# A change to a kernel

A Trainium2 kernel in raw Bass. Each change is traced through the code before it is run; then its result is given, and at the end why.

## The inputs

From the reference program:

~~~python
D_MODEL = 1024
BATCH = 1
SEQ = 512
DEPTH = 1
D_MIX = D_MODEL
D_ATTN = D_MIX // 2
N_ATTN_HEADS = 8
HEAD_DIM = D_ATTN // N_ATTN_HEADS
D_CONV = D_MIX - D_ATTN
CONV_WIDTH = 31
Q_BLOCK = 128
D_IN_PROJ = 3 * D_ATTN + N_ATTN_HEADS + 2 * D_CONV
N_KEYS = 128
N_EXPERTS = N_KEYS * N_KEYS
PEER_HEADS = 8
PEER_QUERY_DIM = 256
PEER_HALF = PEER_QUERY_DIM // 2
PEER_TOPK = 16
PEER_CHUNK = 128
D_PLE = 256
EPS = 1e-6
LN_EPS = 1e-5
kernel_name = "hymba_fox_conformer_peer_layer"
_drawn_inputs = setup_inputs
def setup_inputs(seed: int = 0) -> dict:
    key = jax.random.key(seed)
    ks = jax.random.split(key, 24)
    f32 = jnp.float32
    nrm = lambda k, shape, sc: jax.random.normal(k, shape, f32) * sc
    gain = lambda k, shape: 1.0 + 0.05 * jax.random.normal(k, shape, f32)
    L = DEPTH
    return {
        "x": nrm(ks[0], (BATCH, SEQ, D_MODEL), 1.0),
        "p": nrm(ks[1], (DEPTH, BATCH, SEQ, D_PLE), 1.0),
        "ln_mix": gain(ks[2], (L, D_MODEL)),
        "w_in": nrm(ks[3], (L, D_MODEL, D_IN_PROJ), D_MODEL ** -0.5),
        "b_fgate": 2.0 + 0.5 * jax.random.normal(ks[4], (L, N_ATTN_HEADS), f32),
        "q_norm": gain(ks[5], (L, HEAD_DIM)),
        "k_norm": gain(ks[6], (L, HEAD_DIM)),
        "conv_w": nrm(ks[7], (L, CONV_WIDTH, 1, D_CONV), CONV_WIDTH ** -0.5),
        "conv_b": nrm(ks[8], (L, D_CONV), 0.02),
        "conv_ln_g": gain(ks[9], (L, D_CONV)),
        "conv_ln_b": nrm(ks[10], (L, D_CONV), 0.02),
        "attn_out_norm": gain(ks[11], (L, D_ATTN)),
        "conv_out_norm": gain(ks[12], (L, D_CONV)),
        "w_out": nrm(ks[13], (L, D_MIX, D_MODEL), D_MIX ** -0.5),
        "ln_ffn": gain(ks[14], (L, D_MODEL)),
        "w_peer_q": nrm(ks[15], (L, D_MODEL, PEER_HEADS * PEER_QUERY_DIM), D_MODEL ** -0.5),
        "sub_keys1": nrm(ks[16], (L, N_KEYS, PEER_HALF), PEER_HALF ** -0.5),
        "sub_keys2": nrm(ks[17], (L, N_KEYS, PEER_HALF), PEER_HALF ** -0.5),
        "expert_u": nrm(ks[18], (L, N_EXPERTS, D_MODEL), D_MODEL ** -0.5),
        "expert_v": nrm(ks[19], (L, N_EXPERTS, D_MODEL), PEER_HEADS ** -0.5),
        "ln_pl": gain(ks[20], (L, D_MODEL)),
        "w_pl_gate": nrm(ks[21], (L, D_MODEL, D_MODEL), D_MODEL ** -0.5),
        "w_pl_proj": nrm(ks[22], (L, D_PLE, D_MODEL), D_PLE ** -0.5),
    }
def setup_inputs(seed=0):
    import zlib
    import numpy as np
    out = dict(_drawn_inputs(seed))
    spreads = {}
    factors = {'conv_ln_b': 3.472, 'ln_pl': 8.0}
    for name, (base, spread) in spreads.items():
        noise = np.random.default_rng([zlib.crc32(name.encode()), seed]).standard_normal(out[name].shape)
        drawn = base * np.exp(spread * noise) if base else spread * noise
        out[name] = __import__('jax').numpy.asarray(drawn.astype(out[name].dtype))
    for name, factor in factors.items():
        out[name] = (out[name] * factor).astype(out[name].dtype)
    return out
~~~

## The kernel

This version passes the check below. Parts that the changes do not touch are left out, as marked.

~~~python
from contextlib import ExitStack
import concourse.bass as bass
from concourse import mybir
from concourse.alu_op_type import AluOpType as ALU
F32, F32R, BF16, U32 = mybir.dt.float32, mybir.dt.float32r, mybir.dt.bfloat16, mybir.dt.uint32
ACT = mybir.ActivationFunctionType
AX = mybir.AxisListType
P = 128
D = 1024
S = 512
TT = S // P
KC = D // P
DA = 512
CC = DA // P
H = 8
DH = DA // H
CW = 31
PH = 8
TOP = 16
NK = 128
PLE = 256
EPS, LN_EPS = 1e-6, 1e-5
NEG = -1e38
PROJ = 0
GLU = PROJ + PLE // P
FG = GLU + 2 * CC
QK = FG + 1
VV = QK + 2 * CC
WO = VV + CC
# ... lines 30 to 41 left out
UNITS = P // 8
C_LNMIX, C_LNFFN, C_LNPL, C_YG = 0, KC, 2 * KC, 3 * KC
C_QN = 4 * KC
C_KN = C_QN + 1
C_BF = C_KN + 1
# ... lines 47 to 52 stand in the diff
    ctx = ExitStack()
    with ctx:
        def sb(name, shape, dt=F32):
            return ctx.enter_context(nc.sbuf_tensor(name, shape, dt))
        def sem(name):
            return ctx.enter_context(nc.semaphore(name))
# ... lines 59 to 66 left out
        ident = sb("ident", [P, P])
        iota = sb("iota", [P, P])
        epsc = sb("epsc", [P, 2])
# ... lines 70 to 74 left out
        diag = sb("diag", [P, TT, 2, P])
        xf = sb("xf", [P, 2, S])
        junk = sb("junk", [P, D])
        ps = ctx.enter_context(nc.psum_tensor("ps", [P, 8, S], F32))
        front = ctx.enter_context(ExitStack())
# ... lines 80 to 92 stand in the diff
        bn = fb("bn", [P, TT, 6])
        mv = fb("mv", [P, TT, 2])
        lsd = fb("lsd", [P, TT])
        lrs = fb("lrs", [P, TT])
        with ExitStack() as only_projection:
            def ob(name, shape, dt=F32):
                return only_projection.enter_context(nc.sbuf_tensor(name, shape, dt))
            p_raw = ob("p_raw", [P, PLE // P, S])
            p_hi = ob("p_hi", [P, PLE // P, S], F32R)
            p_lo = ob("p_lo", [P, PLE // P, S], F32R)
        qk = fb("qk", [P, 2 * CC, S])
        with ExitStack() as before_attention:
            def ob(name, shape, dt=F32):
# ... lines 106 to 122 stand in the diff
            return peer.enter_context(nc.sbuf_tensor(name, shape, dt))
        kT = eb("kT", [P, 2, NK])
        qp = eb("qp", [P, 2, S])
        hout = eb("hout", [P, RING, S])
# ... lines 127 to 168 left out
        p_in, col_in, row_in, key_in = (sem(n) for n in ("p_in", "col_in", "row_in", "key_in"))
        x_in = [sem(f"x_in{t}") for t in range(TT)]
        w_in = [sem(f"w_in{i}") for i in range(RING)]
        consts = sem("consts")
        qgain_done = sem("qgain_done")
        hi_done, lo_done = sem("hi_done"), sem("lo_done")
        mm_done = sem("mm_done")
        p_hi_done, p_lo_done = sem("p_hi_done"), sem("p_lo_done")
        pp_act, pp_dve = sem("pp_act"), sem("pp_dve")
        NORMS = ("x", "y", "h1", "h2")
        sq_done = {n: sem("sq_" + n) for n in NORMS}
        ms_done = {n: sem("ms_" + n) for n in NORMS}
        sd_done = {n: sem("sd_" + n) for n in NORMS}
        rs_done = {n: sem("rs_" + n) for n in NORMS}
        diag_done = {n: sem("diag_" + n) for n in NORMS}
        tr_done = {n: sem("tr_" + n) for n in NORMS}
        xf_done = {n: sem("xf_" + n) for n in NORMS}
# ... lines 186 to 200 stand in the diff
        h_stored = [sem(f"h_stored{i}") for i in range(RING)]
        st_done, st_used, rt_a, vd_done, vexp_done, egb_done = (
            sem(n) for n in ("st_done", "st_used", "routing_steps", "vd_done", "vexp_done", "egb_done"))
        egs_done, eg_tr, egT_done, ghi_done, glo_done = (
            sem(n) for n in ("egs_done", "eg_tr", "egT_done", "ghi_done", "glo_done"))
        oh_done, g_mm, g_out = (sem(n) for n in ("oh_done", "g_mm", "g_out"))
        g_stored = [sem("g_stored0"), sem("g_stored1")]
        hq_in, gq_in = [sem("hq_in0"), sem("hq_in1")], [sem("gq_in0"), sem("gq_in1")]
        zero_done, acc_open = sem("zero_done"), sem("acc_open")
        cf_done, chi_done, clo_done = sem("cf_done"), sem("chi_done"), sem("clo_done")
        sg_done, sgp_pre, ov_done = sem("sg_done"), sem("sgp_pre"), sem("ov_done")
        out_done = [sem(f"out_done{i}") for i in range(4)]
# ... lines 213 to 216 left out
        def split_hi(act, s, g=None):
# ... lines 218 to 222 left out
            act.activation(whi[:, slot(s)], raw[:, slot(s)], ACT.Copy).then_inc(hi_done, 1)
        def split_lo(dve, s, g=None):
# ... lines 225 to 227 left out
            dve.tensor_tensor(wlo[:, slot(s)], raw[:, slot(s)], whi[:, slot(s)], ALU.subtract).then_inc(lo_done, 1)
        def u_tile(pe, s, bank, g=None):
# ... lines 230 to 232 left out
            for k in range(KC):
                pe.matmul(ps[:, bank], wl[:, k], ahi[:, k], start=(k == 0), stop=False)
                pe.matmul(ps[:, bank], wh[:, k], alo[:, k], start=False, stop=False)
                last = pe.matmul(ps[:, bank], wh[:, k], ahi[:, k], start=False, stop=(k == KC - 1))
            last.then_inc(mm_done, 1)
        def v_tile(pe, s, a_hi, a_lo, first, final, g=None):
            wait(pe, lo_done, s + 1, g)
            for t in range(TT):
                tok = slice(t * P, (t + 1) * P)
                for n, (a, w) in enumerate(((a_lo, whi), (a_hi, wlo), (a_hi, whi))):
                    for half in range(2):
                        last = pe.matmul(ps[:, 2 * t + half], a[:, tok], w[:, slot(s), half * S:(half + 1) * S],
                                         start=(first and n == 0), stop=(final and n == 2))
            last.then_inc(mm_done, 1)
        def norm_src(name, t, g):
            if name == "y":
                return (att, yc)[g][:, t]
# ... lines 250 to 254 left out
        def norm_act_squares(act, name, t):
            n = NORMS.index(name)
            for g in range(groups(name)):
                act.activation(junk[:, g * width(name):(g + 1) * width(name)], norm_src(name, t, g), ACT.Square,
                               accum_out=ss[:, n, t, g:g + 1]).then_inc(sq_done[name], 1)
        def norm_act_root(act, name, t):
            n, G = NORMS.index(name), groups(name)
            act.wait_ge(ms_done[name], t + 1)
            act.activation(sd[:, n, t, :G], ms[:, n, t, :G], ACT.Sqrt).then_inc(sd_done[name], 1)
        def norm_dve_mean(dve, name, t):
            n, G = NORMS.index(name), groups(name)
            dve.wait_ge(sq_done[name], G * (t + 1))
            dve.tensor_scalar(ms[:, n, t, :G], ss[:, n, t, :G], 1.0 / width(name), EPS, ALU.mult,
                              ALU.add).then_inc(ms_done[name], 1)
        def norm_dve_diag(dve, name, t):
            n, G = NORMS.index(name), groups(name)
            dve.wait_ge(sd_done[name], t + 1)
            dve.reciprocal(rs[:, n, t, :G], sd[:, n, t, :G]).then_inc(rs_done[name], 1)
            dve.wait_ge(rs_done[name], t + 1)
            for g in range(G):
                dve.tensor_scalar(diag[:, t, g], ident[:], rs[:, n, t, g:g + 1], None,
                                  ALU.mult).then_inc(diag_done[name], 1)
        def norm_pe(pe, name, t):
            G = groups(name)
            for b in range(2):
                g = b if G == 2 else 0
                pe.wait_ge(diag_done[name], G * t + g + 1)
                for c in range(4):
                    col = c if G == 2 else 4 * b + c
                    last = pe.matmul(ps[:, 2 * t + b, c * P:(c + 1) * P],
                                     norm_src(name, t, g)[:, col * P:(col + 1) * P], diag[:, t, g],
                                     start=True, stop=True)
                last.then_inc(tr_done[name], 1)
# ... lines 288 to 290 left out
        def norm_dve_gain(dve, name, n):
# ... lines 292 to 296 left out
            dve.tensor_tensor(xf[:, n % 2].rearrange("p (c t) -> p c t", c=4),
                              ps[:, n].rearrange("p (c t) -> p c t", c=4),
                              colc[:, g0:g0 + 4].unsqueeze(2).broadcast_to([P, 4, P]),
                              ALU.mult).then_inc(xf_done[name], 1)
        def norm_act_hi(act, name, n):
            act.wait_ge(xf_done[name], n + 1)
            act.activation(norm_dst(ahi, n // 2, n % 2), xf[:, n % 2].rearrange("p (c t) -> p c t", c=4),
                           ACT.Copy).then_inc(nhi_done[name], 1)
        def norm_dve_lo(dve, name, n):
            dve.wait_ge(nhi_done[name], n + 1)
            dve.tensor_tensor(norm_dst(alo, n // 2, n % 2), xf[:, n % 2].rearrange("p (c t) -> p c t", c=4),
                              norm_dst(ahi, n // 2, n % 2), ALU.subtract).then_inc(nlo_done[name], 1)
        def norm_dve_split(dve, name):
            for n in range(2 * TT + 1):
                if n < 2 * TT:
# ... lines 312 to 317 stand in the diff
                return []
            at = [0, 1, 2][(j - 4) % 3] + 4 * ((j - 4) // 3)
            return [at, at + 1] if (j - 4) % 3 == 2 else [at]
        block = ctx.enter_context(nc.Block())
        @block.sync
        def _(sp):
# ... lines 324 to 335 left out
            sp.dma_start(lnrows[:], rows).then_inc(row_in, 16)
# ... lines 337 to 374 left out
                t, half = n // 2, n % 2
                sp.wait_ge(ov_done, n + 1)
                sp.dma_start(out[t * P:(t + 1) * P, half * S:(half + 1) * S], ov[:, n % 4]).then_inc(out_done[n % 4], 16)
            for i in range(4):
# ... lines 379 to 413 stand in the diff
                               ACT.Copy).then_inc(vt_done, 1)
            act.wait_ge(p_in, 16)
            act.activation(p_hi[:], p_raw[:], ACT.Copy).then_inc(p_hi_done, 1)
            for s in range(2):
# ... lines 418 to 428 left out
            for b in range(4):
                act.activation(pp[:, b // 2, (b % 2) * S:(b % 2 + 1) * S], ps[:, b], ACT.Copy).then_inc(pp_act, 1)
            for s in range(RING, GLU + LEAD):
# ... lines 432 to 435 left out
            act.wait_ge(consts, N_CONSTS)
            for s in range(GLU, WO):
                split_hi(act, s + LEAD)
                if s < FG:
                    if (s - GLU) % 2 == 0:
                        c = (s - GLU) // 2
# ... lines 442 to 444 left out
                        act.activation(sig[:, c % 2], ps[:, 0], ACT.Sigmoid).then_inc(sig_done, 1)
                elif s == FG:
                    act.wait_ge(mm_done, s + 1)
                    act.activation(fz[:, 0], ps[0:H, 0], ACT.Identity,
                                   bias=colc[0:H, C_BF:C_BF + 1]).then_inc(f_act, 1)
                    act.wait_ge(f_act, 1)
                    act.activation(fz[:, 1], fz[:, 0], ACT.Abs).then_inc(f_act, 1)
                    act.wait_ge(f_act, 2)
                    act.activation(fz[:, 2], fz[:, 1], ACT.Exp, scale=-1.0).then_inc(f_act, 1)
                    act.wait_ge(f_act, 3)
                    act.activation(fz[:, 3], fz[:, 2], ACT.Ln, bias=1.0).then_inc(f_act, 1)
                elif s < VV:
                    n = s - QK
                    act.wait_ge(mm_done, s + 1)
# ... lines 459 to 475 stand in the diff
                    act.activation(vT[:, n % 2], ps[:, s % 2], ACT.Copy).then_inc(vT_done, 1)
# ... lines 477 to 499 stand in the diff
                norm_act_squares(act, "y", t)
            for t in range(TT):
                norm_act_root(act, "y", t)
            act.wait_ge(mm_done, WO)
# ... lines 504 to 516 left out
            for s in range(PQ, EU + 1):
                n = s - PQ
                if s < EU:
# ... lines 520 to 523 left out
                    act.activation(qp[:, n % 2], ps[:, s % 2], ACT.Copy).then_inc(u_free, 1)
                if n >= 1:
                    act.wait_ge(sc_mm, n)
                    act.activation(sc[:, :, (n - 1) * NK:n * NK],
                                   ps[:, 2 + (n - 1) % 2].rearrange("p (t k) -> p t k", t=TT),
                                   ACT.Copy).then_inc(sc_done, 1)
# ... lines 530 to 536 left out
            def routing_turn(it, g=None):
                if it >= 1:
                    wait(act, st_used, it, g, 1)
                act.activation(st[:], sc[:, turn(it, g, 1)].rearrange("p (h k) -> p h k", k=NK),
                               ACT.Copy).then_inc(st_done, 1)
# ... lines 542 to 545 left out
                act.activation(vd[:], vd[:], ACT.Exp).then_inc(vexp_done, 1)
# ... lines 547 to 614 left out
            for n in range(2 * TT):
                if n >= 2:
                    act.wait_ge(ov_done, n - 1)
                act.activation(sg[:, n % 2], ps[:, n], ACT.Sigmoid).then_inc(sg_done, 1)
        @block.vector
        def _(dve):
            dve.wait_ge(p_hi_done, 1)
            dve.tensor_tensor(p_lo[:], p_raw[:], p_hi[:], ALU.subtract).then_inc(p_lo_done, 1)
# ... lines 623 to 626 left out
            dve.wait_ge(consts, N_CONSTS)
# ... lines 628 to 634 left out
            for s in range(RING, GLU + LEAD):
                split_lo(dve, s)
            dve.wait_ge(col_in, 16)
            dve.tensor_scalar(qgain[:], colc[:, C_QN:C_QN + 1], DH ** -0.5, None, ALU.mult).then_inc(qgain_done, 1)
            norm_dve_split(dve, "x")
            conv = [0]
            def conv_taps(count, channels):
                for _ in range(count):
                    n = conv[0]
                    if n >= channels * CW:
                        return
                    conv[0] += 1
                    c, w = n // CW, n % CW
                    src = glu[:, c, w:w + S]
                    tap = colc[:, C_CW + c * CW + w:C_CW + c * CW + w + 1]
                    if w == 0:
                        dve.wait_ge(glu_done, c + 1)
                        dve.tensor_scalar(cy[:, c], src, tap, colc[:, C_CB + c:C_CB + c + 1], ALU.mult,
                                          ALU.add).then_inc(conv_done, 1)
                    else:
# ... lines 655 to 670 stand in the diff
                if s < FG and (s - GLU) % 2 == 1:
                    c = (s - GLU) // 2
                    dve.wait_ge(mm_done, s + 1)
                    dve.wait_ge(sig_done, c + 1)
                    dve.tensor_tensor(glu[:, c, CW - 1:], ps[:, 1], sig[:, c % 2], ALU.mult).then_inc(glu_done, 1)
                if s == FG + 1:
                    dve.wait_ge(f_act, 4)
                    dve.scalar_tensor_tensor(fz[:, 1], fz[:, 0], 0.0, fz[:, 3], ALU.min,
                                             ALU.subtract).then_inc(negf_done, 1)
# ... lines 680 to 709 stand in the diff
                    n = (q + 1) * P
# ... lines 711 to 744 stand in the diff
                norm_dve_diag(dve, "y", t)
            norm_dve_split(dve, "y")
            for s in range(WO, WO + KC):
                split_lo(dve, s + LEAD)
            dve.wait_ge(mm_done, WO + KC)
            for t in range(TT):
                dve.tensor_tensor(xs[:, t].rearrange("p (b n) -> p b n", b=2), ps[:, 2 * t:2 * t + 2],
                                  xs[:, t].rearrange("p (b n) -> p b n", b=2), ALU.add).then_inc(h1_done, 1)
# ... lines 753 to 760 left out
            def routing_turn(it, g=None):
                n = [0]
                def step(ins):
                    n[0] += 1
                    ins.then_inc(rt_a, 1)
                    return n[0]
                def need(k):
                    dve.wait_ge(rt_a, k)
                def top16(top_at, idx_at, src, rest):
                    k = [step(dve.max(top_at(r)[:, 0:8], src(r))) for r in range(len(rest))]
                    need(k[-1])
                    k = [step(dve.match_replace(rest[r], top_at(r)[:, 0:8], src(r), NEG)) for r in range(len(rest))]
                    for r in range(len(rest)):
                        step(dve.max_index(idx_at(r)[:, 0:8], top_at(r)[:, 0:8], src(r)))
                    need(k[-1])
                    k = [step(dve.max(top_at(r)[:, 8:16], rest[r])) for r in range(len(rest))]
                    need(k[-1])
                    for r in range(len(rest)):
                        last = step(dve.max_index(idx_at(r)[:, 8:16], top_at(r)[:, 8:16], rest[r]))
                    return last
                def candidates(h0):
                    shape = [P, PH // 2, TOP, TOP]
                    return step(dve.tensor_tensor(
                        cand[:], v16[:, h0:h0 + 4, 0].unsqueeze(3).broadcast_to(shape),
                        v16[:, h0:h0 + 4, 1].unsqueeze(2).broadcast_to(shape), ALU.add))
                def resolve(h0):
                    hs = slice(h0, h0 + 4)
                    shape = [P, PH // 2, TOP, TOP]
                    step(dve.tensor_scalar(ab[:, 0, hs], ic[:, hs], 4, None, ALU.logical_shift_right))
                    k = step(dve.tensor_scalar(ab[:, 1, hs], ic[:, hs], 15, None, ALU.bitwise_and))
                    need(k)
                    k = step(dve.tensor_copy(abf[:, :, hs], ab[:, :, hs]))
# ... lines 793 to 808 left out
                for j in range(STEP):
                    split_lo(dve, EU + it * STEP + j + LEAD, g)
                    if j < PH:
                        last = top16(lambda r: v16[:, j, r], lambda r: i16[:, j, r], lambda r: st[:, 2 * j + r],
# ... lines 813 to 816 left out
                    else:
# ... lines 818 to 822 left out
                        last = top16(lambda r: vs[:, h], lambda r: ic[:, h],
# ... lines 824 to 828 left out
                        if h % 4 == 3:
                            need(last)
                            last = resolve(h - 3)
# ... lines 832 to 844 left out
            def gate_turn(it, g=None):
                for j in range(STEP):
# ... lines 847 to 851 left out
                    for u in units(j):
# ... lines 853 to 855 left out
                        for i in range(8):
# ... lines 857 to 860 left out
                            last = dve.tensor_scalar(oh1l[:, u % 2, i], iota[:], egT[:, 0, t], glo[:, t],
# ... lines 862 to 870 left out
            def coef_make(m, g=None):
# ... lines 872 to 880 left out
                dve.tensor_tensor(cf[:, m % 2].rearrange("p (c t) -> p c t", c=S // CHUNK), a, w,
                                  ALU.mult).then_inc(cf_done, 1)
            def coef_lo(m, g=None):
# ... lines 884 to 886 left out
                dve.tensor_tensor(clo[:, m % 4], cf[:, m % 2], chi[:, m % 4], ALU.subtract).then_inc(clo_done, 1)
# ... lines 888 to 903 left out
            for t in range(TT):
                dve.tensor_tensor(xs[:, t].rearrange("p (b n) -> p b n", b=2), ps[:, 2 * t:2 * t + 2],
                                  xs[:, t].rearrange("p (b n) -> p b n", b=2), ALU.add).then_inc(h2_done, 1)
# ... lines 907 to 913 left out
            for n in range(2 * TT):
                t, half = n // 2, n % 2
                part = slice(half * S, (half + 1) * S)
                dve.wait_ge(sg_done, n + 1)
                dve.tensor_tensor(sg[:, n % 2], sg[:, n % 2], pp[:, t, part], ALU.mult).then_inc(sgp_pre, 1)
# ... lines 919 to 921 left out
                dve.tensor_tensor(ov[:, n % 4], sg[:, n % 2], xs[:, t, part], ALU.add).then_inc(ov_done, 1)
        @block.tensor
        def _(pe):
            pe.wait_ge(p_lo_done, 1)
            for s in range(PROJ, GLU):
                v_tile(pe, s, p_hi[:, s - PROJ], p_lo[:, s - PROJ], s == PROJ, s == GLU - 1)
            pe.wait_ge(pp_act, 4)
            pe.wait_ge(pp_dve, 4)
            for t in range(TT):
                norm_pe(pe, "x", t)
# ... lines 932 to 940 stand in the diff
                    pe.wait_ge(vt_done, n - 1)
                for t in range(TT):
                    last = pe.transpose(ps[:, 4 + n % 2, t * P:(t + 1) * P], vT[:, n % 2, t * P:(t + 1) * P], ident[:])
                last.then_inc(v_tr, 1)
            def bank_wait(s):
                p = s - 2
                if p < GLU:
                    return
                if p < FG:
                    c = (p - GLU) // 2
                    pe.wait_ge(glu_done if (p - GLU) % 2 else sig_done, c + 1)
                elif p == FG:
                    pe.wait_ge(f_act, 1)
                elif p < VV:
                    pe.wait_ge(qkraw_done, p - QK + 1)
                else:
                    pe.wait_ge(vT_done, p - VV + 1)
            for s in range(GLU, WO):
                bank_wait(s)
# ... lines 960 to 967 stand in the diff
                n, rows_h = (q + 1) * P, slice((h % 2) * DH, (h % 2 + 1) * DH)
                bank = ps[:, 2 + i % 2]
                if i >= 2:
# ... lines 971 to 978 stand in the diff
                if i >= 2:
                    pe.wait_ge(pT_done, i - 1)
                for k in range(q + 1):
                    last = pe.transpose(ps[:, 4 + i % 2, k * P:(k + 1) * P], pr[:, i % 3, k * P:(k + 1) * P], ident[:])
                last.then_inc(pT_tr, 1)
# ... lines 984 to 997 stand in the diff
                    att_logits(i)
                if 1 <= i <= len(HEADS):
# ... lines 1000 to 1013 stand in the diff
            for s in range(WO, PQ):
                v_tile(pe, s, ahi[:, s - WO], alo[:, s - WO], s == WO, s == PQ - 1)
            for t in range(TT):
                norm_pe(pe, "h1", t)
            pe.wait_ge(nlo_done["h1"], 2 * TT)
            pe.wait_ge(key_in, 16)
            for s in range(PQ, EU + 1):
# ... lines 1021 to 1025 left out
                if n >= 1:
# ... lines 1027 to 1030 left out
                    for t in range(TT):
                        last = pe.matmul(ps[:, 2 + m % 2, t * NK:(t + 1) * NK], qp[:, m % 2, t * P:(t + 1) * P],
                                         kT[:, m % 2], start=True, stop=True)
                    last.then_inc(sc_mm, 1)
# ... lines 1035 to 1040 left out
            def gate_turn(it, g=None):
                for j in range(STEP):
                    expert_u((TT + it) * STEP + j, g)
                    if j == 1:
# ... lines 1045 to 1047 left out
                        for i in range(3):
                            last = pe.transpose(ps[:, 6, i * P:(i + 1) * P], egs[:, i], ident[:])
                        last.then_inc(eg_tr, 1)
                    for u in units(j):
                        k = UNITS * it + u
                        wait(pe, oh_done, k + 1, g, UNITS)
                        for half in range(2):
# ... lines 1055 to 1057 left out
                            for i in range(4):
                                t = half * 4 + i
                                dst = ps[:, 2 + q % 4, i * NK:(i + 1) * NK]
                                pe.matmul(dst, oh2[:, u % 2, t], oh1h[:, u % 2, t], start=True, stop=False)
                                last = pe.matmul(dst, oh2[:, u % 2, t], oh1l[:, u % 2, t], start=False, stop=True)
# ... lines 1063 to 1142 left out
~~~

## The check

Each version is built for the chip and then run in the instruction-level simulator with its race detector on. The run must end, and the outputs must be finite and agree with the reference within bounds. A version can fail by a data race, a semaphore race, a deadlock, NaN or inf, wrong values, a read of memory that it has not written, or a refusal by the build. The simulator fills memory that was never written with NaN and refuses most reads of bytes that still belong to an earlier tile. The race detector takes semaphore waits and drains, with what follows from them, as order. Queue order serves between TensorE's matmuls and transposes, except in the row-tile case below; on another engine it does not order a compute instruction's write after an earlier compute instruction's read, whatever the distance. It also counts as data races, when nothing orders them, two engines on one PSUM bank and 32-partition quadrant, reads included; two matmuls from different row tiles of one tiling mode into one bank and quadrant; and two Pool instructions in which different Q7 cores both read or both write the same 16 partitions, the cores being counted from each operand's start partition. A wait on an engine's compute instruction covers its earlier compute instructions. Most reads of SBUF or PSUM bytes last written under another tensor's name are refused, padding included.

## Change 1, to the kernel above

~~~diff
--- before.py
+++ after.py
@@ -47,6 +47,7 @@
 C_CB = C_BF + 1
 C_CW = C_CB + CC
 C_END = C_CW + CC * CW
+N_CONSTS = 26
 def slot(s):
     return s % RING
 def hybrid_layer(nc, x, pT, stream, cols, rows, keysT, out, act_dram, gate_dram):
@@ -80,13 +81,18 @@
         def fb(name, shape, dt=F32):
             return front.enter_context(nc.sbuf_tensor(name, shape, dt))
         lnrows = fb("lnrows", [P, 2, DA])
-        negmask = fb("negmask", [P, P])
-        blk = fb("blk", [P, P])
-        sel = fb("sel", [H, H, P])
-        glu = fb("glu", [P, CC, CW - 1 + S])
+        negmask = fb("negmask", [P, P], BF16)
+        identb = fb("identb", [P, P], BF16)
+        blk = fb("blk", [P, 2 * CC, 2 * H])
+        self_ = fb("self_", [P, H, P], BF16)
+        selq = fb("selq", [P, 2 * CC, P], BF16)
+        glu_flat = fb("glu_flat", [P, CC * (CW - 1 + S)])
+        glu = glu_flat[:].rearrange("p (c n) -> p c n", c=CC)
+        yc = glu_flat[:, 0:TT * DA].rearrange("p (t n) -> p t n", t=TT)
         cy = fb("cy", [P, CC, S])
-        vt = fb("vt", [P, TT, DA])
-        negf = fb("negf", [H, S])
+        vt = fb("vt", [P, TT, DA + DH])
+        f3 = fb("f3", [P, S], BF16)
+        r3 = fb("r3", [P, S], BF16)
         nmax = fb("nmax", [P, TT * H])
         den = fb("den", [P, TT * H])
         rden = fb("rden", [P, TT * H])
@@ -106,17 +112,16 @@
                 return before_attention.enter_context(nc.sbuf_tensor(name, shape, dt))
             sig = ob("sig", [P, 2, S])
             sq = ob("sq", [P, 2, S])
-            qkraw = ob("qkraw", [P, 4, S])
-            rt = ob("rt", [P, 2, S])
-            rr = ob("rr", [P, S])
-        fz = qkraw[0:H]
+            rt = ob("rt", [2 * H, S])
+            rr = ob("rr", [2 * H, 2, S])
+            fz = ob("fz", [H, 4, S])
+            negf = ob("negf", [H, 2, S])
+            mid = ob("mid", [2 * H, S], BF16)
         vT = sig
         pr = fb("pr", [P, 3, S])
         pT_sb = fb("pT_sb", [P, 2, S])
         att = fb("att", [P, TT, DA])
-        ct = pr[:, 0:2]
-        csg = pT_sb
-        yc = fb("yc", [P, TT, DA])
+        csg = fb("csg", [P, 2, DA])
         front.close()
         peer = ctx.enter_context(ExitStack())
         def eb(name, shape, dt=F32):
@@ -186,15 +191,17 @@
         nhi_done = {n: sem("nhi_" + n) for n in NORMS}
         nlo_done = {n: sem("nlo_" + n) for n in NORMS}
         sig_done, glu_done, conv_done = sem("sig_done"), sem("glu_done"), sem("conv_done")
-        f_act, negf_done = sem("f_act"), sem("negf_done")
-        sqk_done, qkraw_done, qk_sum, rt_done, rr_done, qk_done = (
-            sem(n) for n in ("sqk_done", "qkraw_done", "qk_sum", "rt_done", "rr_done", "qk_done"))
+        f_act, negf_done, f3_done = sem("f_act"), sem("negf_done"), sem("f3_done")
+        sqk_done, qkraw_done, qk_sum, rt_done, rr_done, r3_done, qk_rms, qk_done = (
+            sem(n) for n in ("sqk_done", "qkraw_done", "qk_sum", "rt_done", "rr_done", "r3_done", "qk_rms",
+                             "qk_done"))
         vT_done, v_tr, vt_done = sem("vT_done"), sem("v_tr"), sem("vt_done")
         logits, max_done, exp_done, pT_tr, pT_done, o_done, rden_done, att_done = (
             sem(n) for n in ("logits", "max_done", "exp_done", "pT_tr", "pT_done", "o_done", "rden_done",
                              "att_done"))
-        cy_tr, ln_dve, lsd_done, ct_done, csg_done, yc_done = (
-            sem(n) for n in ("cy_tr", "ln_dve", "lsd_done", "ct_done", "csg_done", "yc_done"))
+        cy_tr, ln_stat, ln_mean, ln_sub, lsd_done, lrs_done, ln_gain, ln_out, csg_done, yc_done = (
+            sem(n) for n in ("cy_tr", "ln_stat", "ln_mean", "ln_sub", "lsd_done", "lrs_done", "ln_gain", "ln_out",
+                             "csg_done", "yc_done"))
         h1_done, h2_done = sem("h1_done"), sem("h2_done")
         u_free = sem("u_free")
         qp_done, sc_mm, sc_done = sem("qp_done"), sem("sc_mm"), sem("sc_done")
@@ -312,6 +319,7 @@
                     norm_dve_gain(dve, name, n)
                 if n >= 1:
                     norm_dve_lo(dve, name, n - 1)
+        LN_AT = 14
         HEADS = [(q, h) for q in range(TT) for h in range(H)]
         def units(j):
             if j < 4:
@@ -379,35 +387,45 @@
                 sp.wait_ge(out_done[i], 16 * 2 * TT // 4)
         @block.gpsimd
         def _(pool):
-            pool.memset(ident[:], 0.0).then_inc(consts, 1)
-            pool.memset(negmask[:], 0.0).then_inc(consts, 1)
-            pool.memset(sel[:], 0.0).then_inc(consts, 1)
-            pool.memset(blk[:], 0.0).then_inc(consts, 1)
-            pool.wait_ge(consts, 4)
-            pool.affine_select(out=ident[:], in_=ident[:], compare_op=ALU.not_equal, fill=1.0, base=0,
-                               pattern=[[-1, P]], channel_multiplier=1).then_inc(consts, 1)
-            pool.affine_select(out=negmask[:], in_=negmask[:], compare_op=ALU.is_ge, fill=NEG, base=0,
-                               pattern=[[-1, P]], channel_multiplier=1).then_inc(consts, 1)
-            pool.affine_select(out=sel[:], in_=sel[:], compare_op=ALU.not_equal, fill=1.0, base=0,
-                               pattern=[[-1, H], [0, P]], channel_multiplier=1).then_inc(consts, 1)
-            pool.wait_ge(consts, 7)
-            for b in range(2):
-                pool.memset(blk[b * DH:(b + 1) * DH, b * DH:(b + 1) * DH], 1.0).then_inc(consts, 1)
-            pool.wait_ge(consts, 9)
-            pool.iota(iota[:], pattern=[[1, P]], base=0, channel_multiplier=0,
-                      allow_small_or_imprecise_dtypes=True).then_inc(consts, 1)
-            pool.memset(glu[:, :, 0:CW - 1], 0.0).then_inc(consts, 1)
-            pool.memset(epsc[:, 0:1], EPS).then_inc(consts, 1)
-            pool.memset(epsc[:, 1:2], LN_EPS).then_inc(consts, 1)
-        N_CONSTS = 13
+            n = [0]
+            def step(ins):
+                ins.then_inc(consts, 1)
+                n[0] += 1
+                if n[0] < N_CONSTS:
+                    pool.wait_ge(consts, n[0])
+            step(pool.memset(ident[:], 0.0))
+            step(pool.affine_select(out=ident[:], in_=ident[:], compare_op=ALU.not_equal, fill=1.0, base=0,
+                                    pattern=[[-1, P]], channel_multiplier=1))
+            step(pool.memset(epsc[:, 0:1], EPS))
+            step(pool.memset(epsc[:, 1:2], LN_EPS))
+            step(pool.memset(glu[:, :, 0:CW - 1], 0.0))
+            step(pool.memset(blk[:], 0.0))
+            for i in range(2):
+                step(pool.affine_select(out=blk[i * DH:(i + 1) * DH], in_=blk[i * DH:(i + 1) * DH],
+                                        compare_op=ALU.not_equal, fill=1.0, base=-i,
+                                        pattern=[[-2, 2 * CC], [1, 2 * H]], channel_multiplier=0))
+            step(pool.memset(negmask[:], 0.0))
+            step(pool.affine_select(out=negmask[:], in_=negmask[:], compare_op=ALU.is_ge, fill=NEG, base=0,
+                                    pattern=[[-1, P]], channel_multiplier=1))
+            step(pool.tensor_copy(identb[:], ident[:]))
+            step(pool.memset(self_[:], 0.0))
+            step(pool.memset(selq[:], 0.0))
+            step(pool.memset(f3[:], 0.0))
+            step(pool.memset(r3[:], 0.0))
+            step(pool.memset(vt[:, :, DA:], 0.0))
+            for base in (0, 32, 64):
+                step(pool.affine_select(out=self_[base:base + 32], in_=self_[base:base + 32],
+                                        compare_op=ALU.not_equal, fill=1.0, base=0,
+                                        pattern=[[-1, H], [0, P]], channel_multiplier=1))
+                for i in range(2):
+                    part = selq[base:base + 32, :, i * DH:(i + 1) * DH]
+                    step(pool.affine_select(out=part, in_=part, compare_op=ALU.not_equal, fill=1.0, base=-i,
+                                            pattern=[[-2, 2 * CC], [0, DH]], channel_multiplier=1))
+            step(pool.iota(iota[:], pattern=[[1, P]], base=0, channel_multiplier=0,
+                           allow_small_or_imprecise_dtypes=True))
+            assert n[0] == N_CONSTS
         @block.scalar
         def _(act):
-            def qk_root(n):
-                act.wait_ge(qk_sum, n + 1)
-                if n >= 2:
-                    act.wait_ge(rr_done, n - 1)
-                act.activation(rt[:, n % 2], ps[:, 2 + n % 2], ACT.Sqrt, bias=epsc[:, 0:1],
-                               scale=1.0 / DH).then_inc(rt_done, 1)
             def v_copy(n):
                 act.wait_ge(v_tr, n + 1)
                 act.activation(vt[:, :, n * P:(n + 1) * P], ps[:, 4 + n % 2].rearrange("p (t c) -> p t c", t=TT),
@@ -459,17 +477,13 @@
                     if n >= 2:
                         act.wait_ge(qk_sum, n - 1)
                     act.activation(sq[:, n % 2], ps[:, s % 2], ACT.Square).then_inc(sqk_done, 1)
-                    if n == 0:
-                        act.wait_ge(negf_done, 3)
-                    if n >= 4:
-                        act.wait_ge(qk_done, n - 3)
-                    act.activation(qkraw[:, n % 4], ps[:, s % 2], ACT.Copy).then_inc(qkraw_done, 1)
-                    if n >= 1:
-                        qk_root(n - 1)
+                    act.activation(qk[:, n], ps[:, s % 2], ACT.Copy).then_inc(qkraw_done, 1)
                 else:
                     n = s - VV
                     if n == 0:
-                        qk_root(2 * CC - 1)
+                        act.wait_ge(qk_sum, 2 * CC)
+                        act.activation(rt[:], ps[0:2 * H, 2], ACT.Sqrt, bias=epsc[0:2 * H, 0:1],
+                                       scale=1.0 / DH).then_inc(rt_done, 1)
                     act.wait_ge(mm_done, s + 1)
                     if n >= 2:
                         act.wait_ge(v_tr, n - 1)
@@ -477,23 +491,34 @@
                     if n >= 1:
                         v_copy(n - 1)
             v_copy(CC - 1)
-            for i, (q, h) in enumerate(HEADS):
-                n = (q + 1) * P
-                act.wait_ge(max_done, i + 1)
-                if i >= 3:
-                    act.wait_ge(pT_tr, i - 2)
-                act.activation(pr[:, i % 3, :n], ps[:, 2 + i % 2, :n], ACT.Exp, bias=nmax[:, i:i + 1],
-                               accum_out=den[:, i:i + 1]).then_inc(exp_done, 1)
-            for t in range(TT):
-                act.wait_ge(ln_dve, 2 * t + 2)
-                act.activation(lsd[:, t:t + 1], mv[:, t, 1:2], ACT.Sqrt, bias=epsc[:, 1:2]).then_inc(lsd_done, 1)
-            for t in range(TT):
-                act.wait_ge(ct_done, 3 * t + 3)
-                if t >= 2:
-                    act.wait_ge(yc_done, t - 1)
-                act.activation(csg[:, t % 2], ct[:, t % 2], ACT.Sigmoid).then_inc(csg_done, 1)
-            for t in range(TT):
-                act.wait_ge(att_done, t + 1)
+            for i in range(len(HEADS) + 1):
+                if i == LN_AT + 5:
+                    act.wait_ge(ln_mean, TT)
+                    act.activation(lsd[:], mv[:, :, 1], ACT.Sqrt, bias=epsc[:, 1:2]).then_inc(lsd_done, 1)
+                if i == LN_AT + 9:
+                    for t in range(TT):
+                        act.wait_ge(ln_out, t + 1)
+                        if t >= 2:
+                            act.wait_ge(yc_done, t - 1)
+                        act.activation(csg[:, t % 2], yc[:, t], ACT.Sigmoid).then_inc(csg_done, 1)
+                if i < len(HEADS):
+                    q, h = HEADS[i]
+                    n = (q + 1) * P
+                    act.wait_ge(max_done, i + 1)
+                    if i >= 3:
+                        act.wait_ge(pT_tr, i - 2)
+                    act.activation(pr[:, i % 3, :n], ps[:, 2 + i % 2, :n], ACT.Exp, bias=nmax[:, i:i + 1],
+                                   accum_out=den[:, i:i + 1]).then_inc(exp_done, 1)
+                if i >= 1:
+                    q, h = HEADS[i - 1]
+                    n = (q + 1) * P
+                    act.wait_ge(pT_tr, i)
+                    if i >= 3:
+                        act.wait_ge(o_done, i - 2)
+                    act.activation(pT_sb[:, (i - 1) % 2, :n], ps[:, 4 + (i - 1) % 2, :n],
+                                   ACT.Copy).then_inc(pT_done, 1)
+            for t in range(TT):
+                act.wait_ge(att_done, 2 * t + 2)
                 act.wait_ge(yc_done, t + 1)
                 if t >= 1:
                     act.wait_ge(sq_done["y"], 2 * t)
@@ -655,16 +680,22 @@
                         dve.wait_ge(conv_done, n)
                         dve.scalar_tensor_tensor(cy[:, c], src, tap, cy[:, c], ALU.mult,
                                                  ALU.add).then_inc(conv_done, 1)
+            def three_parts(dst, a, rows_n, left, done):
+                dve.tensor_copy(dst[0:rows_n], a).then_inc(done, 1)
+                dve.wait_ge(done, 1)
+                dve.tensor_tensor(left, a, dst[0:rows_n], ALU.subtract).then_inc(done, 1)
+                dve.wait_ge(done, 2)
+                dve.tensor_copy(mid[0:rows_n], left).then_inc(done, 1)
+                dve.wait_ge(done, 3)
+                dve.tensor_copy(dst[32:32 + rows_n], mid[0:rows_n]).then_inc(done, 1)
+                dve.tensor_tensor(left, left, mid[0:rows_n], ALU.subtract).then_inc(done, 1)
+                dve.wait_ge(done, 5)
+                dve.tensor_copy(dst[64:64 + rows_n], left).then_inc(done, 1)
             def qk_norm(n):
-                dve.wait_ge(rt_done, n + 1)
-                if n >= 1:
-                    dve.wait_ge(qk_done, n)
-                dve.reciprocal(rr[:], rt[:, n % 2]).then_inc(rr_done, 1)
-                dve.wait_ge(rr_done, n + 1)
-                dve.wait_ge(qkraw_done, n + 1)
+                dve.wait_ge(qk_rms, n + 1)
                 dve.wait_ge(qgain_done, 1)
                 gain = colc[:, C_KN:C_KN + 1] if n % 2 else qgain[:]
-                dve.scalar_tensor_tensor(qk[:, n], qkraw[:, n % 4], gain, rr[:], ALU.mult,
+                dve.scalar_tensor_tensor(qk[:, n], qk[:, n], gain, ps[:, 2 + n % 2], ALU.mult,
                                          ALU.mult).then_inc(qk_done, 1)
             for s in range(GLU, WO):
                 split_lo(dve, s + LEAD)
@@ -680,30 +711,50 @@
                     dve.wait_ge(negf_done, 1)
                     dve.tensor_scalar(fz[:, 2], fz[:, 1], -1.0, None, ALU.mult).then_inc(negf_done, 1)
                     dve.wait_ge(negf_done, 2)
-                    dve.tensor_tensor_scan(negf[:], fz[:, 2], fz[:, 2], 0.0, ALU.add,
+                    dve.tensor_tensor_scan(negf[:, 0], fz[:, 2], fz[:, 2], 0.0, ALU.add,
                                            ALU.bypass).then_inc(negf_done, 1)
-                if QK < s <= VV:
-                    qk_norm(s - QK - 1)
+                    dve.wait_ge(negf_done, 3)
+                    three_parts(f3, negf[:, 0], H, negf[:, 1], f3_done)
+                if s == VV + 1:
+                    dve.wait_ge(rt_done, 1)
+                    dve.reciprocal(rr[:, 0], rt[:]).then_inc(rr_done, 1)
+                    dve.wait_ge(rr_done, 1)
+                    three_parts(r3, rr[:, 0], 2 * H, rr[:, 1], r3_done)
+                if s == VV + 2:
+                    for n in range(2 * CC):
+                        qk_norm(n)
                 if s > GLU + 1:
-                    conv_taps(7, max(0, min(CC, (s - GLU) // 2)))
-            conv_taps(CC * CW, CC)
-            def pT_copy(i):
-                q, h = HEADS[i]
-                n = (q + 1) * P
-                dve.wait_ge(pT_tr, i + 1)
-                if i >= 2:
-                    dve.wait_ge(o_done, i - 1)
-                dve.tensor_copy(pT_sb[:, i % 2, :n], ps[:, 4 + i % 2, :n]).then_inc(pT_done, 1)
-            def heads_out(q):
-                cols_q = slice(q * H, (q + 1) * H)
-                dve.wait_ge(exp_done, H * (q + 1))
-                dve.reciprocal(rden[:, cols_q], den[:, cols_q]).then_inc(rden_done, 1)
-                dve.wait_ge(rden_done, q + 1)
-                dve.wait_ge(o_done, H * (q + 1))
-                dve.tensor_tensor(att[:, q].rearrange("p (h d) -> p h d", h=H),
-                                  ps[:, 6 + q % 2].rearrange("p (h d) -> p h d", h=H),
-                                  rden[:, cols_q].unsqueeze(2).broadcast_to([P, H, DH]),
+                    conv_taps(4 if s < VV else 2, max(0, min(CC, (s - GLU) // 2)))
+            def heads_out(q, b):
+                k, hs = 2 * q + b, slice(q * H + 4 * b, q * H + 4 * b + 4)
+                dve.wait_ge(exp_done, hs.stop)
+                dve.reciprocal(rden[:, hs], den[:, hs]).then_inc(rden_done, 1)
+                dve.wait_ge(rden_done, k + 1)
+                dve.wait_ge(o_done, hs.stop)
+                dve.tensor_tensor(att[:, q, 4 * b * DH:4 * (b + 1) * DH].rearrange("p (h d) -> p h d", h=4),
+                                  ps[:, 6 + b, 0:4 * DH].rearrange("p (h d) -> p h d", h=4),
+                                  rden[:, hs].unsqueeze(2).broadcast_to([P, 4, DH]),
                                   ALU.mult).then_inc(att_done, 1)
+            def ln_center(t):
+                dve.wait_ge(cy_tr, t + 1)
+                dve.bn_stats(bn[:, t], ps[:, t % 2]).then_inc(ln_stat, 1)
+                dve.wait_ge(ln_stat, t + 1)
+                dve.bn_aggr(mv[:, t], bn[:, t]).then_inc(ln_mean, 1)
+                dve.wait_ge(ln_mean, t + 1)
+                dve.tensor_scalar(yc[:, t], ps[:, t % 2], mv[:, t, 0:1], None, ALU.subtract).then_inc(ln_sub, 1)
+            def ln_scale(t):
+                if t == 0:
+                    dve.wait_ge(lsd_done, 1)
+                    dve.reciprocal(lrs[:], lsd[:]).then_inc(lrs_done, 1)
+                    dve.wait_ge(lrs_done, 1)
+                    dve.wait_ge(row_in, 16)
+                dve.scalar_tensor_tensor(yc[:, t], yc[:, t], lrs[:, t:t + 1], lnrows[:, 0], ALU.mult,
+                                         ALU.mult).then_inc(ln_gain, 1)
+                dve.wait_ge(ln_gain, t + 1)
+                dve.tensor_tensor(yc[:, t], yc[:, t], lnrows[:, 1], ALU.add).then_inc(ln_out, 1)
+            def swish(t):
+                dve.wait_ge(csg_done, t + 1)
+                dve.tensor_tensor(yc[:, t], yc[:, t], csg[:, t % 2], ALU.mult).then_inc(yc_done, 1)
             for i in range(len(HEADS) + 2):
                 if i < len(HEADS):
                     q, h = HEADS[i]
@@ -711,34 +762,17 @@
                     dve.wait_ge(logits, i + 1)
                     dve.tensor_reduce(nmax[:, i:i + 1], ps[:, 2 + i % 2, :n], AX.X, ALU.max,
                                       negate=True).then_inc(max_done, 1)
-                if 1 <= i <= len(HEADS):
-                    pT_copy(i - 1)
-                if i >= 2 and (i - 2) % H == H - 1:
-                    heads_out((i - 2) // H)
-            for t in range(TT):
-                dve.wait_ge(cy_tr, t + 1)
-                dve.bn_stats(bn[:, t], ps[:, t]).then_inc(ln_dve, 1)
-                dve.wait_ge(ln_dve, 2 * t + 1)
-                dve.bn_aggr(mv[:, t], bn[:, t]).then_inc(ln_dve, 1)
-            for t in range(TT):
-                dve.wait_ge(lsd_done, t + 1)
-                dve.reciprocal(lrs[:, t:t + 1], lsd[:, t:t + 1]).then_inc(ln_dve, 1)
-            dve.wait_ge(row_in, 16)
-            for t in range(TT + 1):
-                if t < TT:
-                    dve.wait_ge(ln_dve, 2 * TT + t + 1)
-                    if t >= 2:
-                        dve.wait_ge(yc_done, t - 1)
-                    dve.tensor_scalar(ct[:, t % 2], ps[:, t], mv[:, t, 0:1], lrs[:, t:t + 1], ALU.subtract,
-                                      ALU.mult).then_inc(ct_done, 1)
-                    dve.wait_ge(ct_done, 3 * t + 1)
-                    dve.tensor_tensor(ct[:, t % 2], ct[:, t % 2], lnrows[:, 0], ALU.mult).then_inc(ct_done, 1)
-                    dve.wait_ge(ct_done, 3 * t + 2)
-                    dve.tensor_tensor(ct[:, t % 2], ct[:, t % 2], lnrows[:, 1], ALU.add).then_inc(ct_done, 1)
-                if t >= 1:
-                    dve.wait_ge(csg_done, t)
-                    dve.tensor_tensor(yc[:, t - 1], ct[:, (t - 1) % 2], csg[:, (t - 1) % 2],
-                                      ALU.mult).then_inc(yc_done, 1)
+                if i >= 2 and (i - 2) % 4 == 3:
+                    heads_out((i - 2) // H, (i - 2) // 4 % 2)
+                if i < LN_AT:
+                    conv_taps(CC * CW if i == LN_AT - 1 else 3, CC)
+                elif i < LN_AT + TT:
+                    ln_center(i - LN_AT)
+                elif LN_AT + 5 <= i < LN_AT + 5 + TT:
+                    ln_scale(i - LN_AT - 5)
+                elif i in (LN_AT + 9, LN_AT + 10):
+                    for t in (0, 1) if i == LN_AT + 9 else (2, 3):
+                        swish(t)
             for t in range(TT):
                 norm_dve_mean(dve, "y", t)
             for t in range(TT):
@@ -932,9 +966,15 @@
             pe.wait_ge(nlo_done["x"], 2 * TT)
             def qk_squares(n):
                 pe.wait_ge(sqk_done, n + 1)
+                pe.matmul(ps[0:2 * H, 2], blk[:, n], sq[:, n % 2], start=(n == 0),
+                          stop=(n == 2 * CC - 1)).then_inc(qk_sum, 1)
+            def qk_spread(n):
+                pe.wait_ge(r3_done, 6)
+                if n == 0:
+                    pe.wait_ge(rt_done, 1)
                 if n >= 2:
-                    pe.wait_ge(rt_done, n - 1)
-                pe.matmul(ps[:, 2 + n % 2], blk[:], sq[:, n % 2], start=True, stop=True).then_inc(qk_sum, 1)
+                    pe.wait_ge(qk_done, n - 1)
+                pe.matmul(ps[:, 2 + n % 2], selq[:, n], r3[:], start=True, stop=True).then_inc(qk_rms, 1)
             def v_transpose(n):
                 pe.wait_ge(vT_done, n + 1)
                 if n >= 2:
@@ -960,8 +1000,13 @@
                 u_tile(pe, s, s % 2)
                 if QK < s <= VV:
                     qk_squares(s - QK - 1)
+                if s == VV + 2:
+                    for n in range(2):
+                        qk_spread(n)
                 if s > VV:
                     v_transpose(s - VV - 1)
+            for n in range(2, 2 * CC):
+                qk_spread(n)
             v_transpose(CC - 1)
             def att_logits(i):
                 q, h = HEADS[i]
@@ -971,8 +1016,8 @@
                     pe.wait_ge(exp_done, i - 1)
                 pe.matmul(bank[:, :n], qk[rows_h, 2 * (h // 2), q * P:(q + 1) * P], qk[rows_h, 2 * (h // 2) + 1, :n],
                           start=True, stop=False)
-                pe.matmul(bank[:, :n], sel[:, h], negf[:, :n], start=False, stop=False)
-                pe.matmul(bank[:, n - P:n], ident[:], negmask[:], start=False, stop=True).then_inc(logits, 1)
+                pe.matmul(bank[:, :n], self_[:, h], f3[:, :n], start=False, stop=False)
+                pe.matmul(bank[:, n - P:n], identb[:], negmask[:], start=False, stop=True).then_inc(logits, 1)
             def att_transpose(i):
                 q, h = HEADS[i]
                 pe.wait_ge(exp_done, i + 1)
@@ -984,14 +1029,15 @@
             def att_values(i):
                 q, h = HEADS[i]
                 pe.wait_ge(pT_done, i + 1)
-                if q >= 2 and h == 0:
-                    pe.wait_ge(att_done, q - 1)
+                if q >= 1 and h % 4 == 0:
+                    pe.wait_ge(att_done, 2 * q - 1 + h // 4)
                 for k in range(q + 1):
-                    last = pe.matmul(ps[:, 6 + q % 2, h * DH:(h + 1) * DH], pT_sb[:, i % 2, k * P:(k + 1) * P],
-                                     vt[:, k, h * DH:(h + 1) * DH], start=(k == 0), stop=(k == q))
+                    last = pe.matmul(ps[:, 6 + h // 4, h % 4 * DH:(h % 4 + 2) * DH],
+                                     pT_sb[:, i % 2, k * P:(k + 1) * P], vt[:, k, h * DH:(h + 2) * DH],
+                                     start=(k == 0), stop=(k == q))
                 last.then_inc(o_done, 1)
             pe.wait_ge(qk_done, 2 * CC)
-            pe.wait_ge(negf_done, 3)
+            pe.wait_ge(f3_done, 6)
             pe.wait_ge(vt_done, CC)
             for i in range(len(HEADS) + 2):
                 if i < len(HEADS):
@@ -1000,14 +1046,15 @@
                     att_transpose(i - 1)
                 if i >= 2:
                     att_values(i - 2)
-            pe.wait_ge(conv_done, CC * CW)
-            pe.wait_ge(exp_done, len(HEADS))
-            for t in range(TT):
-                for c in range(CC):
-                    last = pe.transpose(ps[:, t, c * P:(c + 1) * P], cy[:, c, t * P:(t + 1) * P], ident[:])
-                last.then_inc(cy_tr, 1)
-            pe.wait_ge(ct_done, 3 * TT)
-            pe.wait_ge(att_done, TT)
+                if LN_AT <= i < LN_AT + TT:
+                    t = i - LN_AT
+                    pe.wait_ge(conv_done, CC * CW)
+                    if t >= 2:
+                        pe.wait_ge(ln_sub, t - 1)
+                    for c in range(CC):
+                        last = pe.transpose(ps[:, t % 2, c * P:(c + 1) * P], cy[:, c, t * P:(t + 1) * P], ident[:])
+                    last.then_inc(cy_tr, 1)
+            pe.wait_ge(att_done, 2 * TT)
             for t in range(TT):
                 norm_pe(pe, "y", t)
             pe.wait_ge(nlo_done["y"], 2 * TT)
~~~

### Trace

1. Hunks in order.
- `N_CONSTS = 26` moves to the top.
- Front buffers: `negmask` and the new `identb` are bf16, `blk` is [P,8,16], and `self_`, `selq`, `f3`, `r3` are new bf16 tensors. `glu` and `yc` become views of `glu_flat`, `vt` is 576 wide, and `csg` is its own tensor.
- `rt`, `rr`, `fz`, `negf`, `mid` sit in `before_attention`; `qkraw` goes.
- Semaphores are renamed or added, and `LN_AT = 14` appears.
- Pool: constants are built one at a time.
- ACT: raw q/k goes straight into `qk`, there is one root for all heads, and attention takes over the `pT_sb` copies, `lsd` and `csg`.
- DVE: `three_parts`, in-place `qk_norm`, `heads_out` in halves, and layer norm inside the head loop.
- PE: squares accumulate in bank 2, `qk_spread` is new, values are 128 columns wide over banks 6/7, and the `cy` transposes use banks 0/1.

2. Constant count: ident 2, epsc 2, glu 1, blk 3, negmask 2, identb 1, then self_, selq, f3, r3, vt 5, which makes 16. The loop adds 3*3=9, giving 25, and iota makes 26. The assert holds, and each step waits for the one before, so no Pool pair overlaps. ACT and DVE both have `wait_ge(consts, N_CONSTS)` before using them. PE reaches `blk` only through `sqk_done`, whose ACT producer follows that wait.

3. Patterns. `blk` half i is filled where j-2c-i=0, so column 2n+i sums half i of chunk n. `self_` at each base is filled where p=h. `selq` is filled where p-2c-i=0, so output rows 0..63 of chunk n take row 2n and rows 64..127 take row 2n+1. This takes p as counted from the operand's start partition; the Trainium skill does not say so for this instruction, which leaves a small doubt at bases 32 and 64.

4. `f3` and `r3` have zeros outside the three row groups, by memset, and DVE writes them after `consts`. `three_parts` increments are copy 1, difference 2, mid 3, second copy 4, difference 5, third copy 6. `wait_ge(done, 1)`, 2, 3 and 5 precede each dependent read. The in-place `left` write follows `wait 3`, so the mid copy's read of `left` is finished. When `r3` reuses `mid`, the f3 run's `wait 5` already covers its reads. The inputs of each pair start at partition 0. Three bf16 parts carry about 24 bits, so precision stays near fp32.

5. Does bank 2 accumulate correctly? `qk_squares(n)` starts only at n=0 and adds zeros to other rows. ACT waits `qk_sum` 8, then reads `ps[0:16, 2]`. `qk_spread(0)` overwrites it after `rt_done` 1. Spread 2 waits `qk_done` 1, and spread 7 waits `qk_done` 6. Each bank is therefore read before its rewrite.

6. `qk_norm` no longer waits on `qkraw_done`. Is the ACT write of `qk[:, n]` ordered? `qk_rms` follows `r3_done` 6, which follows DVE's `wait_ge(rt_done, 1)`. The root is behind all eight copies on ACT, and a wait on a compute instruction covers the earlier compute instructions of its engine. The chain closes it. `qk` also lies over `p_raw`/`p_hi`/`p_lo`; ACT's `mm_done` wait comes after PE's projection, which waited `p_lo_done`.

7. Deadlock around VV. DVE s=VV+1 needs `rt_done`, given at ACT s=VV after PE's eighth square, itself issued after `u_tile(VV)`. PE s=VV+2 waits `r3_done` 6 from there. DVE s=VV+2 then wants `qk_rms` 3, issued after PE's s=VV+3 tile. That tile needs only weights split at DVE s=VV+3-LEAD. LEAD's value is left out; with a lead of at least one, that split stands ahead of DVE's wait for `qk_rms` 3. `v_transpose(2)` needs `vT_done` 3 and `vt_done` 1, neither behind DVE. `v_copy(3)` waits for the later `v_transpose(3)`, which DVE's norms free.

8. Logits: the first matmul is fp32 with 64 rows, then come full-height bf16 ones. Even heads use bank 2 with rows 0..63, odd heads bank 3 with rows 64..127, so different half row tiles never share a bank. -1e38 is finite in bf16, and zeros times it stay zero.

9. Values: head h writes columns (h%4)*64 to +128. h=0 covers 0..127, h=1 covers 64..191, h=3 covers 192..319. A new start clears bits but not data, and each head's own half is finished before the neighbour starts; the spill is overwritten by the neighbour or never read. At h=7 the read `vt[:, k, 448:576]` includes 512..575, which Pool zeroed under that name. Reuse: q=1,h=0 waits `att_done` 1, h=4 waits 2; q=3,h=4 waits 6, which is `heads_out(2,1)`. These match.

10. `pT_sb`: the ACT copy j=i-1 waits `o_done` j-1, so values(j-2) are done; transpose j waits `pT_done` j-1. `pr[i%3]` waits `pT_tr` i-2. First trip i=0 runs exp alone, and i=32 copies head 31. DVE i=5 waits `o_done` 4; PE i=5 needs exp 4 and pT copy 3, whose `max_done` 5 came at DVE i=4. No cycle.

11. Layer norm. DVE i=13 flushes conv taps to 124. PE i=14 transposes into bank 0, which no attention step uses; i=16 waits `ln_sub` 1 before reusing it. Writing `yc` over `glu`: `cy_tr` follows `conv_done` 124, so all tap reads are finished, and the tensor name stays `glu_flat`.
Does `ln_scale(3)` read an unfinished `yc[:, 3]`? Nothing waits `ln_sub` 4 directly. The reciprocal at i=19 is issued after that write, and `wait_ge(lrs_done, 1)` covers it.

12. ACT i=19 wants `ln_mean` 4, from DVE i=17, fed by PE i=17, which needs `pT_done` 16 from ACT i=16. ACT i=23 wants `ln_out` 4 (DVE i=22), then `yc_done` 1 and 2. DVE i=23 first reduces head 23; PE's logits 23 need only exp 22, already done. Swishes 0 and 1 follow at `csg_done` 1 and 2. `csg` reuse is guarded by `yc_done`; the in-place swish waits for the sigmoid's read. No loop forms.

13. Norm y: squares wait `att_done` 2t+2 and `yc_done` t+1. PE waits `att_done` 8 and `diag_done`, whose DVE producer follows all bank 0/1 reads; `pT_done` 32 covers ACT's bank 2..5 reads.

14. Space: the base grows 1024 bytes to 25056. `before_attention` becomes 27648 and the later set 22528. The front peak moves from 50656 to 52704, small growth; the total cannot be formed. `pr` and its companions over `sig`..`fz` are written after `r3_done`, `vt_done` and `qk_done` reached PE. The SP waits that guard peer loads over front bytes are left out, though `lnrows`, under `kT`, has not moved.

15. No fault was found. The riskiest new access is `yc` written over `glu_flat`, closed by `dve.wait_ge(cy_tr, t + 1)` behind PE's `conv_done` wait. Residual doubt lies in the partition index of the selects and the unseen lines. The forecast is a pass.

Verdict before the run: it passes the check (chance of passing: 82 in 100).

### Result

The version passed the check.

## Why change 1 passed

A near version deadlocked:

~~~text
DeadlockException: Deadlock detected!
simulate(): machine quiescent with 8 timeline(s) still parked — deadlock:
  Core 0: ACT waits for DVE, DVE waits for PE, PE waits for ACT.
  The program has branches, so an instruction said to be still to come may never run.
  Core 0: ACT is stuck at I-985 (Activation, kernel.py:503): yc_done (Sem191) is 1 and must be >= 2. DVE I-3453 (TensorTensor, kernel.py:757) would add 1, but comes 4 instructions after I-3446, where DVE is stuck; 2 more instructions would add to it.
[cut]
~~~

From that version to this one:

~~~diff
--- before.py
+++ after.py
@@ -771,6 +771,7 @@
                 elif LN_AT + 5 <= i < LN_AT + 5 + TT:
                     ln_scale(i - LN_AT - 5)
-                elif LN_AT + 10 <= i < LN_AT + 10 + TT:
-                    swish(i - LN_AT - 10)
+                elif i in (LN_AT + 9, LN_AT + 10):
+                    for t in (0, 1) if i == LN_AT + 9 else (2, 3):
+                        swish(t)
             for t in range(TT):
                 norm_dve_mean(dve, "y", t)
~~~

The place most easily broken is the trip where ACT stops for layer norm. At i = 23 (`LN_AT + 9`) ACT runs its four sigmoids before head 23's exponential. The sigmoids for t = 2 and 3 wait for `yc_done` 1 and 2, because `csg` has two slots. `exp_done` stands at 23 meanwhile.

PE can still issue `att_logits(24)`, which needs `exp_done` 23. It then stops in `att_transpose(23)`, which needs 24. So `logits` ends at 25, and DVE can pass the reduce at i = 24 but not the one at i = 25, which needs 26. Both swishes that ACT needs must therefore be issued on DVE by i = 24.

The near version ran one swish per trip from `LN_AT + 10`: `swish(0)` at i = 24 and `swish(1)` at i = 25, behind the blocked reduce. Its message fits exactly: `yc_done` is 1 and must reach 2, and ACT waits for DVE, DVE for PE, PE for ACT.

Here `elif i in (LN_AT + 9, LN_AT + 10):` issues swishes 0 and 1 at i = 23. Their `csg_done` 1 and 2 come from sigmoids that wait on no `yc_done`, so the cycle is absent. The rule comes from the code: a wait is met only if its producer is not queued behind something that depends on the waiter.

On a chip. No chip run of this version is shown, and a pass in the simulator leaves that open.

The trace in hindsight. Step 12 decided it: it placed ACT's `yc_done` 1 and 2 against DVE i = 23 and noted that head 23's logits need only `exp_done` 22.

Step 7 is false in "That tile needs only weights": `bank_wait(VV + 3)` also waits for `vT_done` 2, which ACT supplies from its s = VV + 1 trip, so the conclusion stands.

Step 14 is false in "the base grows 1024 bytes to 25056". The printed front tensors through `lrs` sum to 37888 bytes and `qk` adds 16384, making 54272. The peak is then 81920, not 52704; the growth of 2048 is right.

Step 3 rested on a guess about partition counting in the selects, which the pass supports. Step 7 left `LEAD` unseen and step 14 the SP waits; the run showed no fault from either.

To carry over. When one engine's side work is placed inside a loop pipelined over several engines, find the last trip each other engine can reach while it waits, and check that every increment it needs is issued by then, ahead of any blocked instruction on the same queue.
